# A change to a kernel

A Trainium2 kernel in raw Bass. Each change is traced through the code before it is run; then its result is given, and at the end why.

## The inputs

From the reference program:

~~~python
D_MODEL = 2048
BATCH = 1
SEQ = 256
DEPTH = 1
DEC_BATCH = 8
DEC_SEQ = 4
PAST_LEN = 2048
PAGE_SIZE = 128
N_MEM = 256
D_MIX = D_MODEL
D_A = D_MIX // 4
D_B = D_MIX // 4
D_C = D_MIX // 2
CONV_A_WIDTH = 31
S5_GROUP = 16
S5_GROUPS = D_B // S5_GROUP
S5_STATE = 64
SSD_HEAD_DIM = 64
SSD_HEADS = D_C // SSD_HEAD_DIM
SSD_GROUPS = 2
SSD_HPG = SSD_HEADS // SSD_GROUPS
SSD_STATE = 128
SSD_CONV_WIDTH = 4
SSD_CHUNK = 128
D_XBC = D_C + 2 * SSD_GROUPS * SSD_STATE
D_IN = 2 * D_A + D_B + D_C + D_XBC + SSD_HEADS
IN_SPLITS = (D_A, 2 * D_A, 2 * D_A + D_B, 2 * D_A + D_B + D_C, 2 * D_A + D_B + D_C + D_XBC)
XA_HEADS = 4
XA_HEAD_DIM = D_MODEL // XA_HEADS
D_FF = 5504
FFN_CONV_WIDTH = 3
EPS = 1e-6
kernel_name = "hymba_style_conv_s5_ssd_hybrid_step"
~~~

The reference program's inputs, by name, type and shape:

~~~text
x_prompt: float32 [1, 256, 2048]
x_sample: float32 [8, 4, 2048]
mem_prompt: float32 [1, 256, 2048]
cache_mem_k: float32 [1, 8, 256, 4, 512]
cache_mem_v: float32 [1, 8, 256, 4, 512]
state_conv_a: float32 [1, 8, 30, 512]
state_s5_re: float32 [1, 8, 32, 64]
state_s5_im: float32 [1, 8, 32, 64]
state_conv_c: float32 [1, 8, 3, 1536]
state_ssd: float32 [1, 8, 16, 64, 128]
state_ffn_conv: float32 [1, 8, 2, 5504]
norm_mix_w: float32 [1, 2048]
w_in: float32 [1, 2048, 4112]
conv_a_w: float32 [1, 31, 512]
conv_a_b: float32 [1, 512]
ln_a_w: float32 [1, 512]
ln_a_b: float32 [1, 512]
s5_lam_re: float32 [1, 32, 64]
s5_lam_im: float32 [1, 32, 64]
s5_log_dt: float32 [1, 32]
s5_b_re: float32 [1, 32, 64, 16]
s5_b_im: float32 [1, 32, 64, 16]
s5_c_re: float32 [1, 32, 16, 64]
s5_c_im: float32 [1, 32, 16, 64]
s5_d: float32 [1, 512]
s5_glu_w: float32 [1, 512, 512]
s5_glu_b: float32 [1, 512]
conv_c_w: float32 [1, 4, 1536]
conv_c_b: float32 [1, 1536]
ssd_dt_bias: float32 [1, 16]
ssd_a_log: float32 [1, 16]
ssd_d: float32 [1, 16]
ssd_norm_w: float32 [1, 1024]
w_out: float32 [1, 2048, 2048]
norm_xa_w: float32 [1, 2048]
norm_mem_w: float32 [1, 2048]
xa_wq: float32 [1, 2048, 2048]
xa_wk: float32 [1, 2048, 2048]
xa_wv: float32 [1, 2048, 2048]
xa_wo: float32 [1, 2048, 2048]
norm_ffn_w: float32 [1, 2048]
ffn_w_gate: float32 [1, 2048, 5504]
ffn_w_up: float32 [1, 2048, 5504]
ffn_conv_w: float32 [1, 3, 5504]
ffn_conv_b: float32 [1, 5504]
ffn_w_down: float32 [1, 5504, 2048]
final_norm_w: float32 [2048]
~~~

## The kernel

This version passes the check below. Parts that the changes do not touch are left out, as marked.

~~~python
import math
from contextlib import ExitStack
import concourse.bass as bass
from concourse import mybir
F32 = mybir.dt.float32
F32R = mybir.dt.float32r
ALU = mybir.AluOpType
ACT = mybir.ActivationFunctionType
AX = mybir.AxisListType
P = 128
D = 2048
KT = D // P
NP, NB, NL = 256, 8, 4
NS = NB * NL
T = NP + NS
GW = 512
GM = GW // P
# ... lines 18 to 23 left out
WC, HC = 4, 3
# ... lines 25 to 30 left out
XH, XD = 4, 512
NM = 256
MT = NM // P
FF = 5504
FT = FF // P
EPS = 1e-6
# ... lines 37 to 43 left out
SERIES = {
# ... lines 45 to 49 left out
    "act_sample": (("kc_hi", 64), ("v_hi", 32)),
    "dve_sample": (("kc_lo", 64), ("v_lo", 32)),
    "dve_setup": (("s5_arg", 2), ("theta", 1), ("bc_padded", 4), ("dt_read", 1), ("dt_dve", 3),
                  ("dt_rows", 1), ("u_done", 8), ("conv_a", 4), ("conv_c_taps", 12)),
# ... lines 54 to 60 stand in the diff
PLACE = {}
for series, kinds in SERIES.items():
    before = 0
# ... lines 64 to 74 left out
    def link(self, ins):
        self.step(ins)
        self.sync()
def hymba_step(nc, I, O):
    ctx = ExitStack()
    sems = {}
    def S(name):
        name = PLACE.get(name, (name, 0))[0]
        if name not in sems:
            sems[name] = ctx.enter_context(nc.semaphore(name))
        return sems[name]
    def at(name, count):
        return S(name), count + PLACE.get(name, (name, 0))[1]
    def alloc(stack, name, shape, dt=F32):
        return stack.enter_context(nc.sbuf_tensor(name, shape, dt))
    with ctx:
        def sb(name, shape, dt=F32):
            return alloc(ctx, name, shape, dt)
        ident = sb("ident", [P, P])
        ones = sb("ones", [P, P])
# ... lines 95 to 102 left out
        xT = sb("xT", [P, KT, T])
        ssq = sb("ssq", [P, T])
        sqt = sb("sqt", [P, T])
        rstd = sb("rstd", [P, T])
        hbuf = sb("hbuf", [P, 2, T])
        raw = sb("raw", [P, 4, 1024])
        msum = sb("msum", [P, 6])
        xsum = sb("xsum", [P, 2, 3])
        pairs = sb("pairs", [P, 2])
        gcol_b = sb("gcol_b", [P, 4])
        def col(base):
            return prm[:, base:base + 1]
        C_MIX, C_XA, C_MEM, C_FFN, C_FIN, C_CAB, C_LNW, C_LNB, C_S5D, C_GLB, C_SNW, C_CCB = \
# ... lines 116 to 214 left out
        whi = sb("whi", [P, 2, 1024], F32R)
        wlo = sb("wlo", [P, 2, 1024], F32R)
        lev = ExitStack()
        qT = alloc(lev, "qT", [P, KT, T])
        kv = alloc(lev, "kv", [P, 2, MT, D])
        kc_hi = alloc(lev, "kc_hi", [P, 2, 4, NM], F32R)
        kc_lo = alloc(lev, "kc_lo", [P, 2, 4, NM], F32R)
# ... lines 222 to 244 left out
        lev.close()
        lev = ExitStack()
# ... lines 247 to 252 stand in the diff
        def vsplit(ap, n):
            return ap.rearrange("p (a b) -> p a b", a=n)
        def up_sample(t):
            return v3(up[:, t, UP:UP + NB * US], US)
# ... lines 257 to 260 left out
        NA = 8 * 8
        NKV = 8 * 8
        NS_B = NA + NKV
        G_OUT, G_Q, G_O, G_FF = 0, 4, 8, 12
        FPAIRS = FF // GW
        FTAIL = (FF - FPAIRS * GW) // P
# ... lines 267 to 273 stand in the diff
        def ssd_at(y, first):
            j, r = divmod(y - first, SSD_STEP)
            return j if r == 0 and 0 <= j < YT else None
        w_in = I["w_in"][0]
# ... lines 278 to 283 left out
        def wait_raw(eng, fill, slot):
            eng.wait_ge(*at(f"raw_loaded{slot}", 16 * (fill + 1)))
# ... lines 286 to 294 left out
        def wait_used_B(eng, g, r):
            if r < 0:
                g, r = g - 1, r + 8
            if isinstance(g, int) and g < 0:
                return
            if r < 7:
                eng.wait_ge(*at("b_slab", 7 * g + (r + 1)))
            elif isinstance(g, int) and g >= NG_B - 2:
                eng.wait_ge(*at("b_acc", 4 * (NG_B - 2) + FTAIL * (g - NG_B + 3)))
            else:
                eng.wait_ge(*at("b_acc", 4 * g + 4))
# ... lines 306 to 313 left out
        def _(sp):
# ... lines 315 to 335 left out
            for g, cg_ in enumerate(GORDER):
                for s in range(8):
                    sl = 8 * g + s
                    wait_used_A(sp, sl - 4)
# ... lines 340 to 343 left out
                if g == 4:
                    sp.wait_ge(*at("s5_prod", 2 * SJ))
# ... lines 346 to 350 left out
            for g in range(8):
                w = I["xa_wk"][0] if g < 4 else I["xa_wv"][0]
                for s in range(8):
                    sl = NA + 8 * g + s
# ... lines 355 to 362 stand in the diff
                        sp.wait_ge(*at("w_lo", 8 * g + (s - 3)))
                    sp.dma_start(slab_dst(s % 4, width), slab_src(w, s, c0, width))\
                      .then_inc(S(f"raw_loaded{s % 4}"), 16)
            def four_groups(w, g0):
                loop(sp, 4, lambda i: split_group(w, g0 + i, i * GW))
# ... lines 368 to 388 stand in the diff
                split_group(I["ffn_w_up"][0], G_FF + 1 + 2 * i, i * GW)
            loop(sp, FPAIRS, gate_up)
            split_group(I["ffn_w_gate"][0], G_FF + 2 * FPAIRS, FPAIRS * GW, FTAIL * P)
            split_group(I["ffn_w_up"][0], G_FF + 1 + 2 * FPAIRS, FPAIRS * GW, FTAIL * P)
            wd = I["ffn_w_down"][0].rearrange("(f p) n -> f p n", p=P)
            for half in range(2):
                c0 = half * DG * P
                def down(f, j):
                    sp.wait_ge(*at("w_lo", NB_DOWN + half * FT + f - 3))
                    slot = (NB_DOWN + half * FT + j) % 4
                    src = wd[f, :, c0:c0 + DG * P] if isinstance(f, int) \
                        else wd[bass.ds(f, 1), :, c0:c0 + DG * P].rearrange("a p n -> p (a n)")
                    sp.dma_start(raw[:, slot, :], src).then_inc(S(f"raw_loaded{slot}"), 16)
                def four(i):
                    for j in range(4):
                        down(4 * i + j, j)
# ... lines 405 to 410 stand in the diff
        def _(pool):
            me = Own(pool, S("pool_step"))
            me.step(pool.memset(ident[:, :], 0.0))
            me.step(pool.memset(ones[:, :], 1.0))
# ... lines 415 to 420 left out
            me.step(pool.affine_select(out=ident[:, :], in_=ident[:, :], compare_op=ALU.not_equal, fill=1.0,
                                       base=0, pattern=[[-1, P]], channel_multiplier=1))
            me.step(pool.affine_select(out=negmask[:, :], in_=negmask[:, :], compare_op=ALU.is_ge, fill=-1e30,
                                       base=0, pattern=[[1, P]], channel_multiplier=-1))
            vneg = v3(negs[:, :], NL)
            me.step(pool.affine_select(out=vneg, in_=vneg, compare_op=ALU.is_ge, fill=-1e30,
                                       base=0, pattern=[[NL, NB], [1, NL]], channel_multiplier=-1))
            me.step(pool.affine_select(out=g4[:, :], in_=g4[:, :], compare_op=ALU.is_ge, fill=0.0,
                                       base=0, pattern=[[-32, 4]], channel_multiplier=1))
# ... lines 430 to 433 left out
            me.step(pool.affine_select(out=vneg, in_=vneg, compare_op=ALU.is_ge, fill=-1e30,
                                       base=0, pattern=[[-NL, NB], [0, NL]], channel_multiplier=1))
            me.step(pool.affine_select(out=g4[:, :], in_=g4[:, :], compare_op=ALU.is_ge, fill=0.0,
                                       base=15, pattern=[[32, 4]], channel_multiplier=-1))
            pool.memset(bpad[:, :, :, :], 0.0).then_inc(S("consts"), 1)
# ... lines 439 to 450 stand in the diff
            for h in range(XH):
                rows_h = bmask[NS * h:NS * (h + 1), :]
                me.link(pool.affine_select(out=rows_h, in_=rows_h, compare_op=ALU.is_ge, fill=0.0,
                                           base=0, pattern=[[-NL, NB]], channel_multiplier=1))
                me.link(pool.affine_select(out=rows_h, in_=rows_h, compare_op=ALU.is_ge, fill=0.0,
                                           base=NL - 1, pattern=[[NL, NB]], channel_multiplier=-1))
# ... lines 457 to 485 left out
            for j in range(YT):
                pool.wait_ge(*at("gated", j + 1))
                dst = ssq if j < 4 else sqt
                me.link(pool.tensor_tensor(hbuf[:, 1, :], zs[:, j, :], zs[:, j, :], ALU.mult))
                q = pool.tensor_tensor(dst[:, :], dst[:, :], hbuf[:, 1, :], ALU.add)
                if j % 4 == 3:
                    q.then_inc(S("gate_sq"), 1)
# ... lines 493 to 499 stand in the diff
                    pool.wait_ge(*at("sum_mm", n + 1))
                me.link(pool.memset(ssq[:, :], 0.0))
                if n == 2:
                    def pair(i, mt=GM):
                        for m in range(mt):
                            pool.wait_ge(*at("silu", 4 * i + m + 1))
                            pool.tensor_tensor(cg[:, m, :], cg[:, m, :], rstd[:, :], ALU.mult)\
# ... lines 507 to 513 stand in the diff
                        pool.memset(pad[:, :, :, :].bitcast(F32), 0.0).then_inc(S("pads"), 1)
                    pool.wait_ge(*at("pv", 8))
# ... lines 516 to 521 stand in the diff
                return pe.matmul(out, lhsT=l, rhs=r, start=start, stop=stop)
            pe.wait_ge(*at("consts", 1))
            pe.wait_ge(*at("x_loaded", 48))
            for k in range(KT):
# ... lines 526 to 530 left out
                pe.transpose(bk[:, NP:T], xtok[0:NS, 2, k * P:(k + 1) * P], ident[0:NS, 0:NS]).then_inc(S("s0_t"), 1)
# ... lines 532 to 535 left out
            pe.transpose(B[0][:, 224:348], rows[0:124, 2, :], ident[0:124, 0:124]).then_inc(S("s0_t"), 1)
            pe.wait_ge(*at("norm_r", 2))
# ... lines 538 to 540 left out
            q.then_inc(S("sum_mm"), 1)
# ... lines 542 to 595 left out
            def export(r):
# ... lines 597 to 607 left out
                else:
# ... lines 609 to 614 left out
                    for t in range(4):
# ... lines 616 to 618 left out
                        else:
                            c0 = (4 * (r - 1) + t) * NB * HC
# ... lines 621 to 634 left out
            def hook_in(x):
# ... lines 636 to 667 left out
                if x == 10:
                    pe.wait_ge(*at("s0_turned", 25))
                    pe.wait_ge(*at("in_read", 4))
                    for r in range(4):
                        for i in range(2):
                            for jt in range(4):
                                l, row = s5_lhs(i, 4 * jt + r)
                                c0 = (4 * i + jt) * NS
# ... lines 676 to 780 left out
            def k_turn(g):
                for i in range(2):
# ... lines 783 to 785 left out
                    for d in range(2):
                        for t in range(MT):
                            c0 = g * GW + (2 * i + d) * P
# ... lines 789 to 877 left out
            def split_group(g, bank0, bank_free, ready, width=GW, between=None):
                for s in range(8):
                    pe.wait_ge(*at("w_lo", 8 * g + (s + 1)))
                    for m in range(width // P):
                        if s == 0:
                            bank_free(m)
                        for kk in range(2):
                            if m == 0:
                                ready(2 * s + kk)
                            k = 2 * s + kk
                            q = split_mm(B[bank0 + m][:, 0:T], s % 2, kk * width + m * P, hhi[:, k, :], hlo[:, k, :],
                                         s == 0 and kk == 0, s == 7 and kk == 1)
                        if s == 7:
                            q.then_inc(S("b_acc"), 1)
                    if s < 7:
                        q.then_inc(S("b_slab"), 1)
                    if between:
                        between(s)
            def never(_):
                pass
            def four_groups(g0, before, read, ready, between=None):
                split_group(g0, 0, before, ready, between=between)
                with pe.Fori(1, 3) as i:
                    split_group(g0 + i, 0, lambda m: pe.wait_ge(*at(read, 4 * i + (m - 3))), never)
                split_group(g0 + 3, 4, never, never)
# ... lines 903 to 914 left out
            four_groups(G_OUT, before_out, "x_out", ready_cat)
            four_groups(G_Q, lambda m: pe.wait_ge(*at("x_out", 9 + m)), "q_read",
                        lambda k: pe.wait_ge(*at("hxa", k + 1)), mean_square(1))
# ... lines 918 to 926 left out
            def p_turn(n):
                pe.wait_ge(*at("p_norm", n + 1))
                if n >= 2:
                    pe.wait_ge(*at("pT", n - 1))
                for t in range(MT):
                    q = pe.transpose(B[2 + n % 2][:, t * P:(t + 1) * P], pr[:, n % 2, t * P:(t + 1) * P], ident[:, :])
                q.then_inc(S("p_t"), 1)
            def p_values(n):
                h, l = divmod(n, 2)
                pe.wait_ge(*at("pT", n + 1))
                if n >= 2:
                    pe.wait_ge(*at("o_lo", n - 1))
                for d in range(4):
                    for t in range(MT):
                        c0 = (4 * h + d) * P
                        q = mm(B[4 + n % 2][:, d * P:(d + 1) * P], vtok[:, t, c0:c0 + P], pT[:, n % 2, t, :],
                               t == 0, t == MT - 1)
                q.then_inc(S("pv"), 1)
# ... lines 945 to 951 stand in the diff
                    for d in range(2):
                        for t in range(MT):
                            c0 = (4 * h + 2 * i + d) * P
                            q = pe.transpose(B[4 + 2 * (u % 2) + i][:, d * NM + t * P:d * NM + (t + 1) * P],
                                             kv[:, b % 2, t, c0:c0 + P], ident[:, :])
                    q.then_inc(S("kc_t"), 1)
            def sample_scores(u):
                b, h = divmod(u, XH)
                pe.wait_ge(*at("kc_lo", 2 * u + 2))
                if h == 0 and b >= 2:
                    pe.wait_ge(*at("s_kept", b - 1))
                for d in range(4):
                    k = 4 * h + d
                    q = padded_mm(B[b % 2][:, 0:NM], (qs_hi[:, k, :, :], qs_lo[:, k, :, :]),
                                  (kc_hi[:, u % 2, d, :], kc_lo[:, u % 2, d, :]), k == 0, k == KT - 1)
                q.then_inc(S("s_scores"), 1)
            def padded_mm(out, left, right, first, last):
                left = [x.rearrange("p h t -> p (h t)") for x in left]
                pe.matmul(out, lhsT=left[0], rhs=right[0], start=first, stop=False)
# ... lines 971 to 981 stand in the diff
            for u in range(NB * XH + 1):
                if u < NB * XH:
# ... lines 984 to 992 left out
            for b in range(NB):
                for h in range(XH):
                    n = XH * b + h
                    pe.wait_ge(*at("v_lo", n + 1))
# ... lines 997 to 1005 stand in the diff
            for d in range(4):
                q = pe.transpose(B[4][:, d * P:(d + 1) * P], osum[:, d * P:(d + 1) * P], ident[:, :])
# ... lines 1008 to 1010 left out
            def ff_columns(s):
# ... lines 1012 to 1017 left out
                for r in range(2):
                    lo, hi_ = (0, 32) if r == 0 else (32, FT)
# ... lines 1020 to 1023 left out
            four_groups(G_O, never, "x_o", lambda k: ready_o(k) if k == 0 else None, ff_columns)
            def before_up(m):
                pe.wait_ge(*at("ff_cols", 3))
                pe.wait_ge(*at("norm_v", 3))
            split_group(G_FF, 0, lambda m: pe.wait_ge(*at("x_o", 9 + m)), lambda k: pe.wait_ge(*at("hffn", k + 1)),
                        between=mean_square(2))
# ... lines 1030 to 1034 left out
            split_group(G_FF + 1 + 2 * FPAIRS, 4, lambda m: pe.wait_ge(*at("act", 4 * FPAIRS + m - 3)), never, FTAIL * P)
            pe.wait_ge(*at("act", FT))
# ... lines 1037 to 1043 left out
            for half in range(2):
                base = half * FT
                def down(f, j, first, last):
                    pe.wait_ge(*at("w_lo", NB_DOWN + base + f + 1))
                    pe.wait_ge(*at("a_lo", base + f + 1))
                    slot = (NB_DOWN + base + j) % 2
                    for m in range(DG):
                        if first and half == 1:
                            pe.wait_ge(*at("x_down", m + 1))
# ... lines 1053 to 1056 left out
                with pe.Fori(1, FT // 4) as i:
                    for j in range(4):
                        down(4 * i + j, j, False, False)
                for j in range(FT % 4):
# ... lines 1061 to 1080 stand in the diff
            me = Own(sc_, S("act_step"))
            def row_load(dst, src):
                sc_.dma_start(dst, src).then_inc(S("rows_loaded"), 16)
            def tiles(ap):
# ... lines 1085 to 1098 left out
            sc_.dma_start(hcol[:, 0:1], I["ssd_a_log"][0].unsqueeze(1)).then_inc(S("hcol_loaded"), 16)
            sc_.dma_start(hcol[:, 1:2], I["ssd_dt_bias"][0].unsqueeze(1)).then_inc(S("hcol_loaded"), 16)
            sc_.wait_ge(*at("x_loaded", 48))
            for t in range(3):
                w = P if t < 2 else NS
                a(hT[:, :, :].rearrange("p a b -> p (a b)")[0:w, 0:D], xtok[0:w, t, :], ACT.Square,
                  accum_out=xsum[0:w, 0, t:t + 1]).then_inc(S("x_sq"), 1)
# ... lines 1106 to 1224 left out
            for t in range(4):
                sc_.wait_ge(*at("centred", t + 1))
                a(th[:, t, :], va[:, t, :], ACT.Square).then_inc(S("conf_sq"), 1)
            in_evac(7)
            for k in range(KT):
                sc_.wait_ge(*at("mem_t", k // 2 + 1))
                a(memT[:, k, :], B[(6, 7, 2, 3)[(k // 2) % 4]][:, (k % 2) * NM:(k % 2 + 1) * NM], ACT.Copy,
                  scale=col(C_MEM + k)).then_inc(S("memT"), 1)
            sc_.wait_ge(*at("conf_read", 1))
            a(rstd[:, :], rstd[:, :], ACT.Sqrt).then_inc(S("conf_s"), 1)
            for t in range(4):
                sc_.wait_ge(*at("conf_scaled", t + 1))
                a(va[:, t, :], va[:, t, :], ACT.Silu, bias=col(C_LNB + t)).then_inc(S("conf_silu"), 1)
            for t in range(4):
                sc_.wait_ge(*at("conf_silu", t + 1))
                a(hhi[:, t, :], va[:, t, :], ACT.Copy).then_inc(S("cat_a_hi"), 1)
# ... lines 1241 to 1247 left out
            sc_.wait_ge(*at("st_s5", 64))
            sc_.wait_ge(*at("st_conv_a", 32))
# ... lines 1250 to 1255 stand in the diff
                if g >= 4:
                    sc_.wait_ge(*at("k_t", 2 * (g - 4) + 2))
                for t in range(MT):
                    sc_.wait_ge(*at("kv_acc", 2 * g + t + 1))
                    a(vtok[:, t, (g % 4) * GW:(g % 4 + 1) * GW], B[t][:, :], ACT.Copy).then_inc(S("kv_read"), 1)
                for t in range(MT):
                    sc_.wait_ge(*at("kv_read", 2 * g + t + 1))
                    sc_.dma_start((O["p_mem_k"] if g < 4 else O["p_mem_v"])[0, 0][t * P:(t + 1) * P, g % 4, :],
                                  vtok[:, t, (g % 4) * GW:(g % 4 + 1) * GW]).then_inc(S("st_kv"), 16)
# ... lines 1265 to 1269 left out
            def ssd_a(j):
                if 0 < j < YT - 1:
                    sc_.wait_ge(*at(f"st_ssd{(j - 1) % 2}", 16 * ((j - 1) // 2 + 1)))
# ... lines 1273 to 1285 left out
                for i in range(2):
# ... lines 1287 to 1289 left out
                    a(s0T[:, 4 * i:4 * i + 4, :], v3(B[6 + i][:, :], P), ACT.Copy).then_inc(S("s0_T"), 1)
            def ssd_b(j):
                sc_.wait_ge(*at("upd_read", 2 * j + 2))
                sc_.dma_start(s0_dst[j], s0[:, j % 2, :, :]).then_inc(S(f"st_ssd{j % 2}"), 16)
            for y in range(NKV):
# ... lines 1295 to 1308 left out
                if y == GATE_AT:
                    for g in range(2):
# ... lines 1311 to 1327 stand in the diff
            def groups_1_to_3(g0, after_slab):
                with sc_.Fori(1, 3) as i:
                    for s in range(8):
                        split(g0 + i, s)
# ... lines 1332 to 1334 left out
            def h_hi(w_col, x_name, k):
                sc_.wait_ge(*at(x_name, k + 1))
                a(hhi[:, k, :], xT[:, k, :], ACT.Copy, scale=col(w_col + k)).then_inc(S("h_hi"), 1)
# ... lines 1338 to 1343 left out
            def first_group_after_norm(n, g, w_col, x_name):
                split(g, 0)
                split(g, 1)
                for k in range(12, KT):
                    h_hi(w_col, x_name, k)
# ... lines 1349 to 1355 stand in the diff
            groups_1_to_3(G_Q, lambda s: None)
            SCALE = 1.0 / math.sqrt(XD)
            for n in range(8 + 1):
# ... lines 1359 to 1364 left out
                if n >= 1:
# ... lines 1366 to 1370 left out
                    a(pT[:, o % 2, :, :], v3(B[2 + o % 2][:, 0:NM], P), ACT.Copy).then_inc(S("pT"), 1)
# ... lines 1372 to 1375 left out
            for h in range(XH):
                a(qs_hi[:, 4 * h:4 * h + 4, h, :], qT[:, 4 * h:4 * h + 4, NP:T], ACT.Copy).then_inc(S("qs_hi"), 1)
            for u in range(NB * XH):
                for i in range(2):
# ... lines 1380 to 1382 left out
                    a(kc_hi[:, u % 2, 2 * i:2 * i + 2, :], v3(B[4 + 2 * (u % 2) + i][:, :], NM), ACT.Copy)\
                        .then_inc(S("kc_hi"), 1)
# ... lines 1385 to 1388 left out
            sc_.wait_ge(*at("pads", 4))
            for h in range(XH):
# ... lines 1391 to 1402 stand in the diff
            sc_.wait_ge(*at("os_t", 1))
            a(hhi[:, :, NP:T].rearrange("p (h d) t -> p h d t", d=4),
              B[4][:, :].rearrange("p (d h t) -> p h d t", d=4, h=XH), ACT.Copy).then_inc(S("os_hi"), 1)
# ... lines 1406 to 1408 left out
            sc_.dma_start(frow[0:3 * FT - 86, 1, :], cw[86:3 * FT, :]).then_inc(S("ff_rows"), 16)
            sc_.dma_start(frow[3 * FT - 86:86, 1, :], tiles(I["ffn_conv_b"][0])).then_inc(S("ff_rows"), 16)
# ... lines 1411 to 1419 left out
            def affine(i, m):
# ... lines 1421 to 1424 left out
                a(cg[:, m, :], gs[:, m, :], ACT.Identity, scale=pcol(2, f), bias=pcol(3, f)).then_inc(S("aff"), 1)
                a(spad[:, m, :, 2:2 + NL], vsplit(gs[:, m, NP:T], NB), ACT.Copy).then_inc(S("aff"), 1)
# ... lines 1427 to 1451 left out
            for r in range(11):
                w = P * (min(4 * r + 4, FT) - 4 * r)
                sc_.wait_ge(*at("fx_t", r + 1))
                a(fx(r)[:, 0:w], B[r % 8][0:18, 0:w], ACT.Copy).then_inc(S("fx_read"), 1)
            sc_.wait_ge(*at("fx_read", 11))
            for room, f0, nf in ((kT, 0, 4096), (vtok, 4096, FF - 4096)):
                rows_ = room[:, :, :].rearrange("p a b -> p (a b)")
                sc_.dma_start(O["p_ffn_conv"][0, 0][:, f0:f0 + nf], rows_[0:2, 0:nf]).then_inc(S("st_ffn"), 16)
                sc_.dma_start(O["s_ffn_conv"][0].rearrange("b r n -> (b r) n")[:, f0:f0 + nf],
                              rows_[2:18, 0:nf]).then_inc(S("st_ffn"), 16)
            for half in range(2):
                base = half * FT
                def down(f, j, turn):
                    n = NB_DOWN + base + j
                    slot = n % 2
                    wait_raw(sc_, (NS_B + n) // 4 + turn, n % 4)
                    if half == 0 and isinstance(f, int) and f < 2:
                        wait_used_B(sc_, NG_B - 1, 6 + f)
                    else:
                        sc_.wait_ge(*at("d_slab", base + f - 1))
                    a(whi[:, slot, :], raw[:, n % 4, :], ACT.Copy).then_inc(S("w_hi"), 1)
                    a(ahi[:, slot, :], one(act, f), ACT.Copy).then_inc(S("a_hi"), 1)
                for j in range(4):
                    down(j, j, 0)
                with sc_.Fori(1, FT // 4) as i:
                    for j in range(4):
# ... lines 1478 to 1499 stand in the diff
            def turned(n, *copies):
                v.wait_ge(*at("s0_t", n + 1))
                for i, (dst, src) in enumerate(copies):
                    q = v.tensor_copy(dst, src)
                q.then_inc(S("s0_turned"), 1)
            for k in range(KT):
                turned(k, (xT[:, k, :], B[4 + k % 3][:, 0:T]))
                if k == 11:
                    v.wait_ge(*at("x_sq", 3))
                    v.tensor_scalar(xsum[:, 0, 0:2], xsum[:, 0, 0:2], 1.0 / D, EPS, ALU.mult, ALU.add)
                    v.tensor_scalar(xsum[0:NS, 0, 2:3], xsum[0:NS, 0, 2:3], 1.0 / D, EPS, ALU.mult, ALU.add)\
                        .then_inc(S("norm_v"), 1)
                if k == 14:
                    v.wait_ge(*at("norm_s", 1))
                    v.reciprocal(xsum[:, 1, 0:2], xsum[:, 0, 0:2]).then_inc(S("norm_r"), 1)
                    v.reciprocal(xsum[0:NS, 1, 2:3], xsum[0:NS, 0, 2:3]).then_inc(S("norm_r"), 1)
# ... lines 1516 to 1521 left out
            v.wait_ge(*at("sum_mm", 1))
            me.link(v.tensor_copy(rstd[:, :], B[7][:, 0:T]))
# ... lines 1524 to 1544 stand in the diff
            v.wait_ge(*at("s5_exp", 1))
            tt(c(1), lr, c(0), ALU.mult).then_inc(S("s5_arg"), 1)
            me.link(tt(c(2), li, c(0), ALU.mult))
            me.link(ts(c(3), c(2), 1.0 / TWO_PI, MAGIC, ALU.mult, ALU.add))
# ... lines 1549 to 1553 left out
            ts(c(5), c(5), -0.5, math.pi / 2, ALU.mult, ALU.add).then_inc(S("s5_arg"), 1)
# ... lines 1555 to 1836 left out
            dst = tokT[:, :, :].rearrange("p (q c) h -> p q c h", q=3)
# ... lines 1838 to 1901 left out
            def split(g, s, width=GW):
                v.wait_ge(*at("w_hi", 8 * g + (s + 1)))
                wsl = slice(0, 2 * width)
                tt(wlo[:, s % 2, wsl], raw[:, s % 4, wsl], whi[:, s % 2, wsl].bitcast(F32), ALU.subtract)\
                    .then_inc(S("w_lo"), 1)
# ... lines 1907 to 1917 left out
            def h_lo(n, w_col, name, k):
                v.wait_ge(*at("h_hi", KT * (n - 1) + k + 1))
# ... lines 1920 to 1934 left out
            def h_lo_early(n, w_col, name):
                def after_slab(s):
                    if s >= 2:
                        for k in (2 * s - 4, 2 * s - 3):
                            h_lo(n, w_col, name, k)
                return after_slab
            def first_group_after_norm(n, g, w_col, name, evac, meanwhile=None):
                split(g, 0)
# ... lines 1943 to 1948 stand in the diff
                v.wait_ge(*at("sum_mm", n + 1))
                v.tensor_scalar(rstd[:, :], B[4][:, 0:T], 1.0 / D, EPS, ALU.mult, ALU.add)\
                    .then_inc(S("norm_v"), 1)
                split(g, 7)
                v.wait_ge(*at("norm_s", n + 1))
# ... lines 1954 to 1960 left out
            for g in range(2):
                v.wait_ge(*at("gate_s", g + 1))
                buf = rstd[:, :] if g == 0 else hbuf[:, 0, :]
                me.link(v.reciprocal(buf, buf))
# ... lines 1965 to 1976 stand in the diff
            first_group_after_norm(1, G_Q, C_XA, "hxa", add_out)
            groups_1_to_3(G_Q, q_scale, lambda s: None)
            for m in range(GM):
                q_scale(3, m)
            SCALE = 1.0 / math.sqrt(XD)
            def row_max(src, n, name):
                me.link(v.reduce_max(sm[:, n, 0:1], src, axis=AX.X))
                ts(sm[:, n, 1:2], sm[:, n, 0:1], -SCALE, None, ALU.mult).then_inc(S(name), 1)
            def normalise(buf, n, name):
                me.link(v.reciprocal(sm[:, n, 3:4], sm[:, n, 2:3]))
                ts(buf, buf, sm[:, n, 3:4], None, ALU.mult).then_inc(S(name), 1)
            for n in range(8 + 1):
# ... lines 1989 to 1993 left out
                if n >= 1:
# ... lines 1995 to 1997 left out
                    tt(hlo[:, 4 * h:4 * h + 4, l * P:(l + 1) * P], v3(B[4 + o % 2][:, :], P),
                       hhi[:, 4 * h:4 * h + 4, l * P:(l + 1) * P].bitcast(F32), ALU.subtract).then_inc(S("o_lo"), 1)
# ... lines 2000 to 2013 left out
            def keep_values(b):
                v.wait_ge(*at("pv_sample", XH * (b + 1)))
                keep(b, "o_kept", osum[:, :], B[2 + b % 2], XD)
            for u in range(NB * XH):
                for i in range(2):
                    v.wait_ge(*at("kc_hi", 2 * u + i + 1))
                    half = slice(2 * i, 2 * i + 2)
                    tt(kc_lo[:, u % 2, half, :], v3(B[4 + 2 * (u % 2) + i][:, :], NM),
                       kc_hi[:, u % 2, half, :].bitcast(F32), ALU.subtract).then_inc(S("kc_lo"), 1)
# ... lines 2023 to 2029 left out
            for h in range(XH):
                v.wait_ge(*at("pTs_hi", 4))
                tt(pTs_lo[:, :, h, h, :], v3(B[4][:, 0:NM], P)[:, :, NS * h:NS * (h + 1)],
                   pTs_hi[:, :, h, h, :].bitcast(F32), ALU.subtract).then_inc(S("pTs_lo"), 1)
# ... lines 2034 to 2042 stand in the diff
            v.wait_ge(*at("os_hi", 1))
            tt(hlo[:, :, NP:T].rearrange("p (h d) t -> p h d t", d=4),
               B[4][:, :].rearrange("p (d h t) -> p h d t", d=4, h=XH),
               hhi[:, :, NP:T].bitcast(F32).rearrange("p (h d) t -> p h d t", d=4), ALU.subtract)\
# ... lines 2047 to 2049 left out
            def ffn_columns():
                v.wait_ge(*at("ff_t", 1))
                v.tensor_copy(fprm[:, :, :], v3(B[5][:, 0:4 * FT], FT)).then_inc(S("ff_cols"), 1)
# ... lines 2053 to 2063 left out
            def gate_scale(i, m):
                f = 4 * i + m
                v.wait_ge(*at("b_acc", 4 * G_FF + 8 * i + m + 1))
                tt(gs[:, m, :], B[m][:, 0:T], rstd[:, :], ALU.mult).then_inc(S("g_read"), 1)
# ... lines 2068 to 2119 left out
            def add_half(hf):
                v.wait_ge(*at("d_slab", (hf + 1) * FT))
                for m in range(DG):
                    x_ = xT[:, DG * hf + m, :]
                    tt(x_, B[m][:, 0:T], x_, ALU.add).then_inc(S("x_down"), 1)
            for half in range(2):
                base = half * FT
                def down(f, j):
                    slot = (NB_DOWN + base + j) % 2
                    v.wait_ge(*at("w_hi", NB_DOWN + base + f + 1))
                    tt(wlo[:, slot, :], raw[:, (NB_DOWN + base + j) % 4, :], whi[:, slot, :].bitcast(F32),
                       ALU.subtract).then_inc(S("w_lo"), 1)
                    v.wait_ge(*at("a_hi", base + f + 1))
# ... lines 2133 to 2139 left out
                with v.Fori(1, FT // 4) as i:
                    for j in range(4):
                        down(4 * i + j, j)
# ... lines 2143 to 2149 stand in the diff
    ("p_conv_c", (1, 1, HC, 1536)), ("p_ssd", (1, 1, NH, HP, NST)), ("p_ffn_conv", (1, 1, 2, FF)),
    ("p_mem_k", (1, 1, NM, XH, XD)), ("p_mem_v", (1, 1, NM, XH, XD)),
    ("s_conv_a", (1, NB, HA, 512)), ("s_s5_re", (1, NB, SG, SP_)), ("s_s5_im", (1, NB, SG, SP_)),
# ... lines 2153 to 2170 left out
~~~

## The check

Each version is built for the chip and then run in the instruction-level simulator with its race detector on. The run must end, and the outputs must be finite and agree with the reference within bounds. A version can fail by a data race, a semaphore race, a deadlock, NaN or inf, wrong values, a read of memory that it has not written, or a refusal by the build. The simulator fills memory that was never written with NaN and refuses most reads of bytes that still belong to an earlier tile.

## Change 1, to the kernel above

~~~diff
--- before.py
+++ after.py
@@ -54,7 +54,7 @@
     "dve_mixers": (("centred", 4), ("conf_read", 1), ("conf_scaled", 4), ("cat_a", 4), ("tok_read", 3),
                    ("gate_read", 2), ("gate_scaled", 8), ("cat_c", 8), ("qs_lo", 4), ("s_kept", 8), ("ps_max", 1),
                    ("ps_norm", 1), ("pTs_lo", 4), ("o_kept", 8), ("os_lo", 1)),
-    "dve_norms": (("hmix", 16), ("hxa", 16), ("hffn", 16), ("hfin", 16)),
+    "dve_norms": (("hmix", 16), ("hxa", 16), ("hffn", 16), ("hfin", 8)),
     "pe_mixers": (("glu_mm", 4), ("ex_mm", 5), ("conf_mm", 2), ("mem_t", 8), ("tok_mm", 1), ("ps_t", 1),
                   ("os_t", 1)),
 }
@@ -247,6 +247,10 @@
         fT = alloc(lev, "fT", [P, KT, T])
         yst = alloc(lev, "yst", [P, 6, 512])
         lev.close()
+        def v_slot(n):
+            if n % 4 < 2:
+                return [x[:, n % 4, :].rearrange("p (t d) -> p t d", t=MT) for x in (whi, wlo)]
+            return [x[:, n % 4 - 2, :, :].rearrange("p (t a) m -> p t (a m)", t=MT) for x in (kc_hi, kc_lo)]
         B = [ctx.enter_context(nc.psum_tensor(f"bank{i}", [P, 512], F32)) for i in range(8)]
         def v3(ap, n):
             return ap.rearrange("p (a b) -> p a b", b=n)
@@ -267,7 +271,8 @@
         NG_B = G_FF + 2 * FPAIRS + 2
         NB_DOWN = NG_B * 8
         DG = 8
-        S5_AT = 13
+        SQ_AT = FT - DG
+        S5_AT = 15
         GLU_AT, EXPORT_AT, CONF_AT = 50, 56, 61
         TOKENS_AT, STATES_AT, CB_AT, SSD_AT, SSD_HALF, SSD_STEP, GATE_AT = 1, 6, 9, 12, 3, 6, 60
         K_TURN_AT = (10, 17, 29, 35)
@@ -355,8 +360,10 @@
                     wait_used_A(sp, sl - 4)
                     sp.dma_start(slab_dst(sl % 4, GW), slab_src(w, s, (g % 4) * GW, GW))\
                       .then_inc(S(f"raw_loaded{sl % 4}"), 16)
-            def split_group(w, g, c0, width=GW):
+            def split_group(w, g, c0, width=GW, between=None):
                 for s in range(8):
+                    if between:
+                        between(s)
                     if isinstance(g, int) and g == 0 and s < 4:
                         wait_used_A(sp, NS_B + s - 4)
                     else:
@@ -368,21 +375,29 @@
             k_rows = I["cache_mem_k"][0].rearrange("b (t p) h d -> b p t (h d)", p=P)
             v_rows = I["cache_mem_v"][0].rearrange("b (t p) h d -> b p t (h d)", p=P)
             four_groups(I["w_out"][0], G_OUT)
-            sp.wait_ge(*at("cat_c", 8))
-            for i in range(2):
-                sp.wait_ge(*at(f"st_ssd{i}", 16 * 4))
-            for b in range(2):
-                sp.dma_start(kv[:, b % 2, :, :], k_rows[b]).then_inc(S(f"kv_loaded{b % 2}"), 16)
-            four_groups(I["xa_wq"][0], G_Q)
+            def load_cache(rows_, b, t):
+                sp.dma_start(kv[:, b % 2, t, :], rows_[b][:, t, :]).then_inc(S(f"kv_loaded{b % 2}"), 16)
+            def early_cache(s):
+                if s == 0:
+                    sp.wait_ge(*at("cat_c", 8))
+                    for i in range(2):
+                        sp.wait_ge(*at(f"st_ssd{i}", 16 * 4))
+                if s % 2:
+                    load_cache(k_rows, s // 4, (s // 2) % 2)
+            split_group(I["xa_wq"][0], G_Q, 0, between=early_cache)
+            with sp.Fori(1, 4) as i:
+                split_group(I["xa_wq"][0], G_Q + i, i * GW)
             for b in range(2, NB):
                 sp.wait_ge(*at("kc_t", 8 * (b - 1)))
-                sp.dma_start(kv[:, b % 2, :, :], k_rows[b]).then_inc(S(f"kv_loaded{b % 2}"), 16)
+                for t in range(MT):
+                    load_cache(k_rows, b, t)
             for b in range(NB):
                 if b < 2:
                     sp.wait_ge(*at("kc_t", 8 * (NB - 1 + b)))
                 else:
                     sp.wait_ge(*at("v_lo", XH * (b - 1)))
-                sp.dma_start(kv[:, b % 2, :, :], v_rows[b]).then_inc(S(f"kv_loaded{b % 2}"), 16)
+                for t in range(MT):
+                    load_cache(v_rows, b, t)
             four_groups(I["xa_wo"][0], G_O)
             def gate_up(i):
                 split_group(I["ffn_w_gate"][0], G_FF + 2 * i, i * GW)
@@ -405,6 +420,16 @@
                 loop(sp, FT // 4, four)
                 for j in range(FT % 4):
                     down(FT - FT % 4 + j, j)
+            for n in range(4):
+                for t in range(3):
+                    w = P if t < 2 else NS
+                    if t == 1:
+                        sp.wait_ge(*at("y_read_d", n + 1))
+                    else:
+                        sp.wait_ge(*at("y_read_a", 2 * n + 1 + t // 2))
+                    dst = O["y_prompt"][0, t * P:(t + 1) * P, n * 512:(n + 1) * 512] if t < 2 \
+                        else O["y_sample"].rearrange("b l d -> (b l) d")[:, n * 512:(n + 1) * 512]
+                    sp.dma_start(dst, yst[0:w, 3 * (n % 2) + t, :]).then_inc(S(f"st_y{n % 2}"), 16)
             for name, n in STORES.items():
                 sp.wait_ge(*at(name, 16 * n))
         @block.gpsimd
@@ -439,12 +464,12 @@
             pool.memset(ssq[:, :], 0.0).then_inc(S("consts"), 1)
             me.sync()
             pool.wait_ge(*at("consts", 2))
-            def squares(n, ready, base):
-                for k in range(KT):
-                    pool.wait_ge(*at(ready, base + k + 1))
+            def squares(ready, tiles=KT):
+                for k in range(tiles):
+                    pool.wait_ge(*at(ready, k + 1))
                     me.link(pool.tensor_tensor(sqt[:, :], xT[:, k, :], xT[:, k, :], ALU.mult))
                     q = pool.tensor_tensor(ssq[:, :], ssq[:, :], sqt[:, :], ALU.add)
-                    if k == KT - 1:
+                    if k == tiles - 1:
                         q.then_inc(S("ssq_done"), 1)
                     else:
                         me.link(q)
@@ -493,7 +518,7 @@
                     pool.wait_ge(*at("gate_sq", j // 4 + 1))
                 else:
                     me.link(q)
-            for n, (ready, base, summed) in enumerate((("x_out", 0, 1), ("x_o", 0, 2), ("x_down", 0, 3))):
+            for n, ready in enumerate(("x_out", "x_o", "x_down")):
                 if n == 0:
                     pool.wait_ge(*at("gate_mm", 2))
                 else:
@@ -507,7 +532,7 @@
                                 .then_inc(S("gate_n"), 1)
                     loop(pool, FPAIRS, pair)
                     pair(FPAIRS, FTAIL)
-                squares(n + 1, ready, base)
+                squares(ready, KT if n < 2 else DG)
                 if n == 0:
                     pool.wait_ge(*at("scores", 8))
                     for pad in (qs_hi, qs_lo):
@@ -516,6 +541,9 @@
                     pool.wait_ge(*at("st_kv", 16 * STORES["st_kv"]))
                     for pad in (pTs_hi, pTs_lo):
                         pool.memset(pad[:, :, :, :, :].bitcast(F32), 0.0).then_inc(S("pads"), 1)
+            pool.wait_ge(*at("ssq_done", 3))
+            for k in range(DG):
+                pool.tensor_scalar(xT[:, k, :], xT[:, k, :], col(C_FIN + k), None, ALU.mult).then_inc(S("xw"), 1)
         @block.tensor
         def _(pe):
             def mm(out, l, r, start=True, stop=True):
@@ -945,7 +973,7 @@
             def turn_k(u):
                 b, h = divmod(u, XH)
                 if h == 0:
-                    pe.wait_ge(*at(f"kv_loaded{b % 2}", 16 * (b // 2 + 1)))
+                    pe.wait_ge(*at(f"kv_loaded{b % 2}", 32 * (b // 2 + 1)))
                 if u >= 2:
                     pe.wait_ge(*at("kc_lo", 2 * (u - 1)))
                 for i in range(2):
@@ -971,11 +999,13 @@
                 pe.matmul(out, lhsT=left[0], rhs=right[1], start=False, stop=False)
                 return pe.matmul(out, lhsT=left[1], rhs=right[0], start=False, stop=last)
             scores(0)
-            for n in range(8):
+            for n in range(8 + 1):
                 if n < 7:
                     scores(n + 1)
-                p_turn(n)
-                p_values(n)
+                if n < 8:
+                    p_turn(n)
+                if n >= 1:
+                    p_values(n - 1)
             pe.wait_ge(*at("p_exp", 8))
             pe.wait_ge(*at("o_lo", 8))
             pe.wait_ge(*at("qs_lo", 4))
@@ -997,9 +1027,8 @@
                     if h == 0 and b >= 2:
                         pe.wait_ge(*at("o_kept", b - 1))
                     for t in range(MT):
-                        c0 = t * XD
                         q = padded_mm(B[2 + b % 2][:, 0:XD], (pTs_hi[:, t, h, :, :], pTs_lo[:, t, h, :, :]),
-                                      (whi[:, n % 2, c0:c0 + XD], wlo[:, n % 2, c0:c0 + XD]),
+                                      [x[:, t, :] for x in v_slot(n)],
                                       h == 0 and t == 0, h == XH - 1 and t == MT - 1)
                     q.then_inc(S("pv_sample"), 1)
             pe.wait_ge(*at("o_kept", NB))
@@ -1061,20 +1090,34 @@
                     f = FT - FT % 4 + j
                     down(f, j, False, f == FT - 1)
             pe.wait_ge(*at("ssq_done", 3))
-            mm(B[0][:, 0:T], ones[:, :], ssq[:, :]).then_inc(S("sum_mm"), 1)
-            pe.wait_ge(*at("x_down", 16))
-            pe.wait_ge(*at("norm_v", 4))
+            pe.wait_ge(*at("x_down", DG + 1))
+            mm(B[0][:, 0:T], ones[:, :], ssq[:, :], True, False)
+            for k in range(DG, KT):
+                pe.wait_ge(*at("fin_sq", k - DG + 1))
+                q = mm(B[0][:, 0:T], ones[:, :], act[:, SQ_AT + k - DG, :], False, k == KT - 1)
+            q.then_inc(S("sum_mm"), 1)
+            pe.wait_ge(*at("x_down", KT))
             for k in range(KT):
-                pe.wait_ge(*at("hfin", k + 1))
+                if k < DG:
+                    pe.wait_ge(*at("xw", k + 1))
+                else:
+                    pe.wait_ge(*at("hfin", k - DG + 1))
                 set_ = (k // 4) % 2
                 if k % 4 == 0 and k >= 8:
-                    pe.wait_ge(*at("y_read", 3 * (k // 4 - 1)))
+                    pe.wait_ge(*at("y_read_a", 2 * (k // 4 - 1)))
+                    pe.wait_ge(*at("y_read_d", k // 4 - 1))
                 for t in range(3):
                     w = P if t < 2 else NS
                     q = pe.transpose(B[1 + 3 * set_ + t][0:w, (k % 4) * P:(k % 4 + 1) * P],
-                                     fT[:, k, t * P:t * P + w], ident[:, :])
+                                     (xT if k < DG else fT)[:, k, t * P:t * P + w], ident[:, :])
                     if k % 4 == 3 and t == 2:
                         q.then_inc(S("y_t"), 1)
+                if k == 3:
+                    pe.wait_ge(*at("norm_v", 4))
+                    for t in range(3):
+                        w = P if t < 2 else NS
+                        q = mm(B[7][0:w, t:t + 1], rstd[:, t * P:t * P + w], ident[:, 0:1])
+                    q.then_inc(S("col_t"), 1)
         @block.scalar
         def _(sc_):
             a = sc_.activation
@@ -1250,6 +1293,11 @@
             sc_.wait_ge(*at("st_conv_c", 96))
             for j in range(2):
                 sc_.dma_start(s0[:, j, :, :], s0_src[j]).then_inc(S(f"s0_loaded{j}"), 16)
+            def split(g, s, width=GW):
+                slot = s % 2
+                wait_raw(sc_, NS_B // 4 + 2 * g + s // 4, s % 4)
+                wait_used_B(sc_, g, s - 2)
+                a(whi[:, slot, 0:2 * width], raw[:, s % 4, 0:2 * width], ACT.Copy).then_inc(S("w_hi"), 1)
             def kv_out(g):
                 if g == 4:
                     sc_.wait_ge(*at("st_kv", 16 * 8))
@@ -1311,17 +1359,15 @@
                         sc_.wait_ge(*at("gate_read", g + 1))
                         buf = rstd[:, :] if g == 0 else hbuf[:, 0, :]
                         a(buf, buf, ACT.Sqrt).then_inc(S("gate_s"), 1)
-                if y == GATE_AT + 2:
+                if y == NKV - 1:
+                    split(G_OUT, 0)
+                    split(G_OUT, 1)
+                if y == NKV - 1:
                     for j in range(YT):
                         sc_.wait_ge(*at("gate_scaled", j + 1))
                         a(hhi[:, 8 + j, :], zs[:, j, :], ACT.Copy).then_inc(S("cat_c_hi"), 1)
                     for i in range(2):
                         sc_.wait_ge(*at(f"st_ssd{i}", 16 * 4))
-            def split(g, s, width=GW):
-                slot = s % 2
-                wait_raw(sc_, NS_B // 4 + 2 * g + s // 4, s % 4)
-                wait_used_B(sc_, g, s - 2)
-                a(whi[:, slot, 0:2 * width], raw[:, s % 4, 0:2 * width], ACT.Copy).then_inc(S("w_hi"), 1)
             def root(n):
                 sc_.wait_ge(*at("norm_v", n + 1))
                 a(rstd[:, :], rstd[:, :], ACT.Sqrt).then_inc(S("norm_s"), 1)
@@ -1349,7 +1395,7 @@
                 for s in range(2, 8):
                     split(g, s)
                 root(n)
-            for s in range(8):
+            for s in range(2, 8):
                 split(G_OUT, s)
             groups_1_to_3(G_OUT, h_hi_early(C_XA, "x_out"))
             first_group_after_norm(1, G_Q, C_XA, "x_out")
@@ -1391,12 +1437,12 @@
                 a(pTs_hi[:, :, h, h, :], v3(B[4][:, 0:NM], P)[:, :, NS * h:NS * (h + 1)], ACT.Copy)\
                     .then_inc(S("pTs_hi"), 1)
             for b in range(NB):
-                sc_.wait_ge(*at(f"kv_loaded{b % 2}", 16 * ((NB + b) // 2 + 1)))
+                sc_.wait_ge(*at(f"kv_loaded{b % 2}", 32 * ((NB + b) // 2 + 1)))
                 for h in range(XH):
                     n = XH * b + h
-                    if n >= 2:
-                        sc_.wait_ge(*at("pv_sample", n - 1))
-                    a(v3(whi[:, n % 2, :], XD), kv[:, b % 2, :, h * XD:(h + 1) * XD], ACT.Copy)\
+                    if n >= 4:
+                        sc_.wait_ge(*at("pv_sample", n - 3))
+                    a(v_slot(n)[0], kv[:, b % 2, :, h * XD:(h + 1) * XD], ACT.Copy)\
                         .then_inc(S("v_hi"), 1)
             sc_.wait_ge(*at("pv_sample", NB * XH))
             split(G_O, 0)
@@ -1478,22 +1524,22 @@
                         down(4 * i + j, j, i)
                 for j in range(FT % 4):
                     down(FT - FT % 4 + j, j, FT // 4)
-            root(3)
+            for k in range(DG, KT):
+                sc_.wait_ge(*at("x_down", k + 1))
+                a(act[:, SQ_AT + k - DG, :], xT[:, k, :], ACT.Square).then_inc(S("fin_sq"), 1)
+            sc_.wait_ge(*at("col_t", 1))
+            a(xsum[:, 0, 0:2], B[7][:, 0:2], ACT.Sqrt)
+            a(xsum[0:NS, 0, 2:3], B[7][0:NS, 2:3], ACT.Sqrt).then_inc(S("norm_s"), 1)
+            sc_.wait_ge(*at("norm_r", 4))
             for n in range(4):
-                for t in range(3):
+                sc_.wait_ge(*at("y_t", n + 1))
+                if n >= 2:
+                    sc_.wait_ge(*at(f"st_y{n % 2}", 16 * 3))
+                for t in (0, 2):
                     w = P if t < 2 else NS
                     slot = 3 * (n % 2) + t
-                    sc_.wait_ge(*at("y_t", n + 1))
-                    if n >= 2:
-                        sc_.wait_ge(*at(f"st_y{n % 2}", 16 * 3))
-                    a(yst[0:w, slot, :], B[1 + slot][0:w, :], ACT.Copy).then_inc(S("y_read"), 1)
-                for t in range(3):
-                    w = P if t < 2 else NS
-                    slot = 3 * (n % 2) + t
-                    sc_.wait_ge(*at("y_read", 3 * n + t + 1))
-                    dst = O["y_prompt"][0, t * P:(t + 1) * P, n * 512:(n + 1) * 512] if t < 2 \
-                        else O["y_sample"].rearrange("b l d -> (b l) d")[:, n * 512:(n + 1) * 512]
-                    sc_.dma_start(dst, yst[0:w, slot, :]).then_inc(S(f"st_y{n % 2}"), 16)
+                    a(yst[0:w, slot, :], B[1 + slot][0:w, :], ACT.Copy, scale=xsum[0:w, 1, t:t + 1])\
+                        .then_inc(S("y_read_a"), 1)
         @block.vector
         def _(v):
             me = Own(v, S("dve_step"))
@@ -1524,21 +1570,6 @@
             for k in range(KT):
                 v.scalar_tensor_tensor(out=hT[:, k, :], in0=xT[:, k, :], scalar=col(C_MIX + k), in1=rstd[:, :],
                                        op0=ALU.mult, op1=ALU.mult).then_inc(S("hmix"), 1)
-            def norm(n, bank, w_col, out, name, lo):
-                v.wait_ge(*at("sum_mm", n + 1))
-                v.tensor_scalar(rstd[:, :], B[bank][:, 0:T], 1.0 / D, EPS, ALU.mult, ALU.add)\
-                    .then_inc(S("norm_v"), 1)
-                v.wait_ge(*at("norm_s", n + 1))
-                me.link(v.reciprocal(rstd[:, :], rstd[:, :]))
-                for k in range(KT):
-                    if lo and k >= 2:
-                        v.wait_ge(*at(name, k - 1))
-                    v.scalar_tensor_tensor(out=out(k), in0=xT[:, k, :], scalar=col(w_col + k), in1=rstd[:, :],
-                                           op0=ALU.mult, op1=ALU.mult).then_inc(S("h32" if lo else name), 1)
-                    if lo and k >= 1:
-                        lo(k - 1)
-                if lo:
-                    lo(KT - 1)
             lr, li = prm[:, C_LR:C_LR + SJ], prm[:, C_LI:C_LI + SJ]
             c = lambda i: sc[:, i, :]
             tt, ts, stt = v.tensor_tensor, v.tensor_scalar, v.scalar_tensor_tensor
@@ -1943,6 +1974,7 @@
                 split(g, 1)
                 for m in range(GM):
                     evac(3, m)
+                for m in range(GM):
                     h_lo(n, w_col, name, 12 + m)
                 for s in range(2, 7):
                     split(g, s)
@@ -1965,12 +1997,14 @@
             for j in range(YT):
                 stt(zs[:, j, :], zs[:, j, :], col(C_SNW + j), rstd[:, :] if j < 4 else hbuf[:, 0, :],
                     ALU.mult, ALU.mult).then_inc(S("gate_scaled"), 1)
+            split(G_OUT, 0)
+            split(G_OUT, 1)
             for j in range(YT):
                 v.wait_ge(*at("cat_c_hi", j + 1))
                 q = tt(hlo[:, 8 + j, :], zs[:, j, :], hhi[:, 8 + j, :].bitcast(F32), ALU.subtract)
                 q.then_inc(S("cat_c"), 1)
             v.wait_ge(*at("cat_c", 8))
-            for s in range(8):
+            for s in range(2, 8):
                 split(G_OUT, s)
             add_out = lambda i, m: x_add(G_OUT, "x_out", i, m)
             groups_1_to_3(G_OUT, add_out, h_lo_early(1, C_XA, "hxa"))
@@ -2034,9 +2068,9 @@
             for n in range(NB * XH):
                 b, h = divmod(n, XH)
                 v.wait_ge(*at("v_hi", n + 1))
-                tt(v3(wlo[:, n % 2, :], XD), kv[:, b % 2, :, h * XD:(h + 1) * XD],
-                   v3(whi[:, n % 2, :], XD).bitcast(F32), ALU.subtract).then_inc(S("v_lo"), 1)
-                if h == 1 and b > 0:
+                v_hi, v_lo = v_slot(n)
+                tt(v_lo, kv[:, b % 2, :, h * XD:(h + 1) * XD], v_hi.bitcast(F32), ALU.subtract).then_inc(S("v_lo"), 1)
+                if h == 3 and b > 0:
                     keep_values(b - 1)
             keep_values(NB - 1)
             split(G_O, 0)
@@ -2143,7 +2177,21 @@
                 for j in range(FT % 4):
                     down(FT - FT % 4 + j, j)
             add_half(1)
-            norm(3, 0, C_FIN, lambda k: fT[:, k, :], "hfin", None)
+            for k in range(DG, KT):
+                ts(fT[:, k, :], xT[:, k, :], col(C_FIN + k), None, ALU.mult).then_inc(S("hfin"), 1)
+                if k == DG + 3:
+                    v.wait_ge(*at("sum_mm", 4))
+                    ts(rstd[:, :], B[0][:, 0:T], 1.0 / D, EPS, ALU.mult, ALU.add).then_inc(S("norm_v"), 1)
+            v.wait_ge(*at("norm_s", 4))
+            v.reciprocal(xsum[:, 1, 0:2], xsum[:, 0, 0:2]).then_inc(S("norm_r"), 1)
+            v.reciprocal(xsum[0:NS, 1, 2:3], xsum[0:NS, 0, 2:3]).then_inc(S("norm_r"), 1)
+            v.wait_ge(*at("norm_r", 4))
+            for n in range(4):
+                slot = 3 * (n % 2) + 1
+                v.wait_ge(*at("y_t", n + 1))
+                if n >= 2:
+                    v.wait_ge(*at(f"st_y{n % 2}", 16 * 3))
+                ts(yst[:, slot, :], B[1 + slot][:, :], xsum[:, 1, 1:2], None, ALU.mult).then_inc(S("y_read_d"), 1)
 OUTPUTS = [
     ("y_prompt", (1, NP, D)), ("y_sample", (NB, NL, D)),
     ("p_conv_a", (1, 1, HA, 512)), ("p_s5_re", (1, 1, SG, SP_)), ("p_s5_im", (1, 1, SG, SP_)),
~~~

### Trace

1. Hunks in order.
- SERIES: `hfin` goes from 16 to 8.
- `v_slot(n)` is added: four slots, two in `whi`/`wlo`, two in `kc_hi`/`kc_lo`.
- `SQ_AT` is 43-8 = 35, and `S5_AT` goes from 13 to 15.
- SP: `split_group` takes `between`; `kv` loads are split by `t` on `kv_loaded0/1`; the y stores move to SP.
- Pool: `squares` takes a tile count; the third call covers 8 tiles; `xw` scales `xT` 0..7.
- PE: `kv_loaded` waits count 32; `p_values` lags by one; `v_slot` operands; the final sum goes into bank 0, transposes into banks 1..6, a column of `rstd` into bank 7.
- ACT: G_OUT splits 0 and 1 move to `y == NKV - 1`; sample V uses four slots; the tail has `fin_sq`, `norm_s`, `y_read_a`.
- DVE: `norm` is removed; G_OUT splits 0 and 1 move earlier; evac and `h_lo` are split into two loops; `keep_values` moves to `h == 3`; the tail has `hfin`, `norm_v`, `norm_r`, `y_read_d`.

2. Cache loads. In `early_cache`, s=1,3,5,7 give (b,t) = (0,0),(0,1),(1,0),(1,1). Each parity gets 32 per b. PE waits `32 * (b // 2 + 1)`: b=0 32, b=6 128. V at b=0 waits `32 * ((8 + 0) // 2 + 1)` = 160, which is 128+32. Can a later pair fill the count early? Load b=2 waits `kc_t` 8, which lies behind PE's wait for 32. V load b=2 waits `v_lo` 4, behind ACT's wait. The counts hold.

3. V slots. `whi[:, n % 4, :]` as (t d) is [P,2,512]; `kc_hi[:, i, :, :]` is [P,4,256], viewed as [P,2,512]. Types are F32R in all four. Slot n%4 is rewritten after `pv_sample` n-3, which is unit n-4 finished: n=4 waits 1, n=31 waits 28. DVE follows `v_hi`, so it inherits that. At n=2 the slot is `kc_hi[:,0]`; its last reader is sample score u=30. ACT is past `pTs_hi`, which follows the probabilities of all the sample scores. That closes this one.

4. `keep_values(b-1)` at n=4b+3 waits `pv_sample` 4b, needing `v_lo` 4b, already issued. PE at b>=2 wants `o_kept` b-1, meaning block b-2, kept at n=4(b-1)+3. For b=2 this is n=7, before n=8. There is no cycle.

5. Prompt attention on PE: trip 0 does scores(1), turn 0; trip 1 scores(2), turn 1, values 0; trip 8 only values 7. `p_turn(n)` needs `pT` n-1, copied by ACT in its trip n-1 after `p_t` n-1, issued on PE two trips back. `p_values(n-1)` needs `pT` n, whose transpose was issued in trip n-1, and `o_lo` n-2. The middle of the ACT and DVE loops is left out; with the printed waits no cycle appears.

6. G_OUT splits. SP loads slab 0 after slab 124 is used, slab 1 after 125. `wait_used_B(g=0, r=-2)` gives g=-1 and returns. On ACT the splits now stand before the `gate_scaled` and `st_ssd` waits. Does `whi` share bytes with a buffer of the mixer phase? The lines that allocate those buffers are left out, so no finding rests on this. `S5_AT` is used only in omitted lines.

7. Tail, Pool and PE. `ssq_done` 3 follows tiles 0..7. `xw` then overwrites `xT` 0..7; each earlier read there is linked, and PE transposes k<8 after `xw` k+1. PE writes bank 0 after `x_down` 9, so DVE has read bank 0. ACT writes `act[:, 35..42, :]` after `x_down` 9..16; DVE gives those only after `d_slab` 86, when the down projection is over. PE adds 8 products to that of `ssq`, `start` only on the `ssq` product, stop at k=15. `sum_mm` becomes 4.

8. Bank 7: `x_down` 16 has passed. The product of `rstd[:, t*P:t*P+w]` with `ident[:, 0:1]` puts `rstd[0,i]` at row i. Three one-column products with start clear bits, not data, by the Trainium skill's PSUM page. ACT takes the root after `col_t`; `norm_s` is 4; DVE takes the reciprocal; `norm_r` was 2 and becomes 4, and both readers wait for 4, DVE included.

9. Output. For n=0..3 ACT reads banks 1,3 or 4,6 and DVE 2 or 5. PE at k=8 waits `y_read_a` 2 and `y_read_d` 1; at k=12, 4 and 2. SP for n=3, t=2 waits `y_read_a` 8, the last. `yst` is reused after `st_y` 48; the first DMA of n=2 is issued only after ACT passed 48. No semaphore race appears.

10. DVE at the end. `add_half(1)` writes `xT[:, 8..15, :]` with `tt(x_, B[m][:, 0:T], x_, ALU.add).then_inc(S("x_down"), 1)`. The next instruction on the queue is `ts(fT[:, k, :], xT[:, k, :], col(C_FIN + k), None, ALU.mult)` at k=8. Does a wait stand between? The removed `norm` began with `v.wait_ge(*at("sum_mm", n + 1))`, behind PE's `x_down` 16. In the new loop the wait for `sum_mm` 4 comes only under `k == DG + 3`, after the multiply of k=11. So k=8,9,10,11 read bytes that DVE itself wrote, with no semaphore wait in between.

11. Does queue order close it? The Trainium skill's VectorE page says the DRAIN does not make a same-engine read after write safe and that the compiler treats such a pair as needing a semaphore. It also says one intervening op removed the stale read in the measurement; here seven writes stand between write 8 and read 8, so silicon may give right values. That is a measurement of timing, not an order a detector can follow. The kernel sets a self-wait for such pairs: `me.link` in `row_max` and `normalise`, and in this diff `v.wait_ge(*at("norm_r", 4))` after the reciprocals. ACT and PE wait on `x_down` for these tiles; DVE has none. Tiles 12..15 are covered by `sum_mm` 4.

12. Evac and `h_lo`: `h_lo` waits `h_hi`, which ACT gives after `x_name` k+1, so DVE's own `xT` write is ordered there through ACT. The same route is missing in step 10.

13. Weighing. Counts, slots and banks agree, and no cycle or illegal operand appears. The fault met first is the read of `xT[:, 8, :]` in the `hfin` loop, unordered by semaphore after DVE's own `x_down` write, present on every schedule. The remaining doubt is whether the detector takes DVE queue order as enough. Second comes the early `whi` split, since the allocation of the mixer-phase buffers is unseen. The forecast is a data race.

Verdict before the run: it fails with a data race (chance of passing: 32 in 100).

### Result

The version failed with a data race.

~~~text
RaceCondition: Single-core race (core 0)
READ(xT) without proper synchronization with prior op WRITE(xT) which is DVE instruction #2013, but this READ is only synchronized with DVE instructions through #2012.
Prior Instruction I-13484 : DVE TensorTensor wait:S[d_slab]>=86 out=[dt.float32@xT_set+2304:[[4608, 128], [1, 288]]] in=[dt.float32@bank0_set:[[512, 128], [1, 288]], dt.float32@xT_set+2304:[[4608, 128], [1, 288]]] op=AluOpType.add  update:S[x_down]++1
Current Instruction I-13492 : DVE TensorScalarPtr out=[dt.float32@fT_set+2304:[[4608, 128], [1, 288]]] in=[dt.float32@xT_set+2304:[[4608, 128], [1, 288]], dt.float32@prm_set+72:[[348, 128], [1, 1]]] op0=AluOpType.mult reverse0=False op1=AluOpType.bypass reverse1=False apply_transpose=False is_tensor_scalar_addr=False is_scalar_tensor_tensor=False is_tensor_tensor_scan=False negate_second_output=False  update:S[dve_norms]++1
~~~

## Trying a fix

Step 10 found this fault. The READ, I-13492, is the `hfin` multiply at k=8 (`xT_set+2304`, 8 × 288); the prior WRITE, I-13484, DVE #2013, is the first add of `add_half(1)`. DVE needs its own wait on `x_down`, per tile, for k=8 to 15.

~~~diff
--- before.py
+++ after.py
@@ -2179,4 +2179,5 @@
             add_half(1)
             for k in range(DG, KT):
+                v.wait_ge(*at("x_down", k + 1))
                 ts(fT[:, k, :], xT[:, k, :], col(C_FIN + k), None, ALU.mult).then_inc(S("hfin"), 1)
                 if k == DG + 3:
~~~

Tile k is the write that raises `x_down` to k+1, so each multiply now follows its own add. All sixteen increments are issued before the first new wait, so no deadlock arises, and later ones follow the counted ones on the same queue, so no semaphore race. The remaining risk is a second fault in the tail that the first one hid, in bank 7, `xsum` or the left-out placement of `fT`; the printed waits there agree, which favours a pass. Chance of passing: 86 in 100.

The patched version passed the check.

The run shows that the waits order DVE's adds before its multiplies, and no second fault showed in the check; the patched version was not run on a chip. The waits for k=12 to 15 add nothing: `v.wait_ge(*at("sum_mm", 4))` already covers those tiles, so DVE needed waits of its own only for k=8 to 11, not up to k=15 as the try says. The change is kept whole. The line `fT = alloc(lev, "fT", [P, KT, T])` is printed, but the forecast's doubt about its placement rests on lines 222 to 244, which are left out and may allocate buffers that share its bytes.

## Why change 1 failed

Queue order on DVE does not make a read after write safe, and here no semaphore wait carried it. The rule comes from the message and the VectorE page of the Trainium skill. Before the change, Pool's `squares` waited for `x_down` 16 ahead of `ssq_done` 3, PE waited for that before the sum, and `norm` began by waiting for `sum_mm`.

On a chip harm is unlikely. The same page measured that one intervening DVE op removes the stale read, and seven stand here between each pair. That is a measurement, not a guarantee, and was not run for this kernel.

The trace in hindsight. Steps 10 and 11 decided it, with the right pair, the right four tiles and the right missing wait. Step 10 is false in one detail: the old `sum_mm` was not "behind PE's `x_down` 16". In the old code PE issued that matmul before `pe.wait_ge(*at("x_down", 16))`; the order came through Pool. Steps 5, 6 and 12 leaned partly on left-out lines. The doubt in step 13, whether the detector accepts DVE queue order, is settled: it does not. In the patched version the check finds no fault in the slots, the early splits or the output tail.

To carry over. When a block is removed or a wait is moved later in a loop, find which earlier writes of the same engine that wait ordered, and check that each read of those bytes on that engine that no longer follows it still has a semaphore wait covering its producer, directly or through another engine, or an explicit drain between the two.
